# A change to a kernel

A Trainium2 kernel in raw Bass. Each change is traced through the code before it is run; then its result is given, and at the end why.

## The inputs

From the reference program:

~~~python
D_MODEL = 2048
BATCH = 1
SEQ = 256
DEPTH = 4
N_MIXERS = 4
N_SSD = (DEPTH + 3) // 4
N_FOX = (DEPTH + 2) // 4
N_MLA = (DEPTH + 1) // 4
N_S5 = DEPTH // 4
ALPHA = (2.0 * DEPTH) ** 0.25
BETA = (8.0 * DEPTH) ** -0.25
LN_EPS = 1e-5
RMS_EPS = 1e-6
Q_BLOCK = 128
SSD_EXPAND = 2
SSD_D_INNER = SSD_EXPAND * D_MODEL
SSD_HEADDIM = 64
SSD_HEADS = SSD_D_INNER // SSD_HEADDIM
SSD_GROUPS = 8
SSD_STATE = 128
SSD_CONV = 4
SSD_CHUNK = 128
SSD_CONV_DIM = SSD_D_INNER + 2 * SSD_GROUPS * SSD_STATE
SSD_IN_DIM = SSD_D_INNER + SSD_CONV_DIM + SSD_HEADS
DT_PROJ_SCALE = 0.1
FOX_HEADS = 16
FOX_HEAD_DIM = D_MODEL // FOX_HEADS
FOX_WIDTH = FOX_HEADS * FOX_HEAD_DIM
FOX_IN_DIM = 4 * FOX_WIDTH + FOX_HEADS
FGATE_PROJ_SCALE = 0.1
MLA_HEADS = 16
MLA_Q_RANK = 512
MLA_KV_RANK = 512
MLA_NOPE = 128
MLA_ROPE = 64
MLA_V = 128
MLA_WIDTH = MLA_HEADS * MLA_V
MLA_IN_DIM = MLA_Q_RANK + MLA_KV_RANK + MLA_ROPE + MLA_WIDTH
ROPE_BASE = 10000.0
S5_WIDTH = D_MODEL
S5_GROUP = 16
def setup_inputs(seed=0):
    out = dict(first_inputs(seed))
    for name, value in second_inputs(seed + 1).items():
        if name != "x":
            out[name + "_2"] = value
    return out
def setup_inputs(seed=0):
    import zlib
    import numpy as np
    out = dict(_drawn_inputs(seed))
    spreads = {}
    factors = {'ssd_conv_b': 5.59,
     'ssd_norm_w': 8.0,
     'mla_q_norm': 8.0,
     'mla_kv_norm': 8.0,
     's5_lambda_re': 64.0,
     's5_lambda_im': 64.0,
     's5_log_step': 64.0,
     's5_b_re': 64.0,
     's5_b_im': 64.0,
     's5_c_re': 64.0,
     's5_c_im': 64.0,
     's5_d': 6.666,
     's5_w_glu': 2.892,
     's5_b_glu': 8.0,
     'g_mix_2': 3.149,
     'diff_lambda_2': 4.531,
     'diff_subln_2': 5.566,
     'g_cross_2': 8.0,
     'g_mem_2': 8.0,
     'g_ffn_2': 4.094,
     'conv_b_2': 28.654,
     'g_final_2': 7.703}
    for name, (base, spread) in spreads.items():
        noise = np.random.default_rng([zlib.crc32(name.encode()), seed]).standard_normal(out[name].shape)
        drawn = base * np.exp(spread * noise) if base else spread * noise
        out[name] = jnp.asarray(drawn.astype(out[name].dtype))
    for name, factor in factors.items():
        out[name] = (out[name] * factor).astype(out[name].dtype)
    return out
~~~

## The kernel

This version passes the check below. Parts that the changes do not touch are left out, as marked.

~~~python
from contextlib import ExitStack
import numpy as np
import concourse.bass as bass
from concourse import mybir
F32 = mybir.dt.float32
F32R = mybir.dt.float32r
I32 = mybir.dt.int32
ACT = mybir.ActivationFunctionType
ALU = mybir.AluOpType
AX = mybir.AxisListType
P = 128
T = 256
TT = T // P
D = 2048
KC = D // P
N = 512
SLOT = 4 * N
RAWS = 2
PARTS = 4
LEAD = 3
# ... lines 21 to 24 left out
SSD_GROUPS, SSD_HEADS, SSD_INNER = 8, 64, 4096
# ... lines 26 to 29 left out
FOX_SLOT = SSD_GROUPS * 16 + 1
MLA_SLOT = FOX_SLOT + 4 * 20 + 1
S5_SLOT = MLA_SLOT + 9 + 4 * 12
CKV_SLOT = S5_SLOT + 64
MIX_SLOT = CKV_SLOT + 8
CROSS_SLOT = MIX_SLOT + 8 * 12
FFN_SLOT = CROSS_SLOT + 8
# ... lines 37 to 39 left out
    at = [0]
# ... lines 41 to 214 left out
class At:
    def __init__(self, first, step=0, it=None):
        self.first, self.step, self.it = first, step, it
    def plus(self, k):
        return At(self.first + k, self.step, self.it)
    def half(self):
        assert self.step % 2 == 0
        return At(self.first // 2, self.step // 2, self.it)
    def times(self, k):
        return At(self.first * k, self.step * k, self.it)
    def value(self):
        return self.first if self.it is None else self.it * self.step + self.first
def wait(engine, sem, at, k=0):
    at = at.plus(k) if isinstance(at, At) else At(at + k)
    if at.it is not None:
        assert at.step + at.first > 0
        engine.wait_ge(sem, at.value())
    elif at.first > 0:
        engine.wait_ge(sem, at.first)
class Claims:
# ... lines 235 to 242 left out
    def claim(self, pair):
        if self.it is None:
            self.used[pair] += 1
            return At(self.used[pair] - 1)
        self.local[pair] += 1
        return At(self.used[pair] - self.start * self.step[pair] + self.local[pair] - 1, self.step[pair], self.it)
# ... lines 249 to 251 left out
def program(nc, a, keep):
# ... lines 253 to 256 left out
    acc = sb("acc", [P, TT, D])
    XH = sb("XH", [P, KC, T], F32R)
    XL = sb("XL", [P, KC, T], F32R)
    raw = sb("raw", [P, RAWS, SLOT])
    WH = sb("WH", [P, PARTS, SLOT], F32R)
    WL = sb("WL", [P, PARTS, SLOT], F32R)
# ... lines 263 to 405 left out
    bank = [banks[:, i, :] for i in range(8)]
# ... lines 407 to 411 left out
    raw_loaded = [sem(f"raw_loaded{i}") for i in range(RAWS)]
    hi_ready = sem("hi_ready")
    lo_ready = sem("lo_ready")
    slots_used = sem("slots_used")
    free = [sem("pair0_free"), sem("pair1_free")]
# ... lines 417 to 419 left out
    src_ready = sem("src_ready")
# ... lines 421 to 423 left out
    half_done = sem("half_done")
# ... lines 425 to 484 left out
    headl_ready = sem("headl_ready")
# ... lines 486 to 551 left out
    def slot_width(n):
        r = n.first + n.step - MIX_SLOT
        if not 0 <= r < CROSS_SLOT - MIX_SLOT:
            return SLOT
        return 4 * 384 if r < 8 or (r - 8) % 12 < 8 else 2 * N
    EARLY = {x + LEAD for x in (FOX_SLOT, MLA_SLOT, S5_SLOT, MIX_SLOT, CROSS_SLOT, FFN_SLOT)}
    def split_high(act, n, early=False):
        if n.it is None and (n.first >= SLOTS or (n.first in EARLY and not early)):
            return
        wait(act, raw_loaded[n.first % RAWS], n.half().times(16), 16)
        wait(act, slots_used, n, 1 - PARTS)
        at = slice(0, slot_width(n))
        nc.scalar.activation(WH[:, n.first % PARTS, at], raw[:, n.first % RAWS, at], ACT.Copy).then_inc(hi_ready, 1)
    def split_low(dve, n, early=False):
        if n.it is None and (n.first >= SLOTS or (n.first in EARLY and not early)):
            return
        wait(dve, hi_ready, n, 1)
# ... lines 569 to 574 stand in the diff
        place = n.first % PARTS
        wh = WH[:, place, 0:chunks * width].rearrange("p (k n) -> p k n", k=chunks)
        wl = WL[:, place, 0:chunks * width].rearrange("p (k n) -> p k n", k=chunks)
        lo, hi = cols or (0, width)
        for k in only or range(chunks):
            for tt in tts:
                out = pairs[pair][tt][:, lo:hi]
                at = slice(tt * P, tt * P + P)
                start, stop = first and k == 0, last and k == chunks - 1
# ... lines 584 to 586 left out
        if done:
            ins.then_inc(slots_used, 1)
    def products_across(pe, n, pair, s, ks=range(4)):
        wait(pe, lo_ready, n, 1)
        place = n.first % PARTS
        wh = WH[:, place, :].rearrange("p (k n) -> p k n", k=4)
        wl = WL[:, place, :].rearrange("p (k n) -> p k n", k=4)
        for k in ks:
            for c in range(4):
                out = banks[:, 2 * pair + c // 2, (c % 2) * T:(c % 2) * T + T]
                at = slice(c * P, c * P + P)
                start, stop = s == 0 and k == 0 and c % 2 == 0, s == 3 and k == 3 and c % 2 == 1
                nc.tensor.matmul(out, wh[:, k, at], XH[:, 4 * s + k, :], start=start, stop=False)
                nc.tensor.matmul(out, wl[:, k, at], XH[:, 4 * s + k, :], start=False, stop=False)
                ins = nc.tensor.matmul(out, wh[:, k, at], XL[:, 4 * s + k, :], start=False, stop=stop)
        if ks[-1] == 3:
            ins.then_inc(slots_used, 1)
# ... lines 604 to 626 stand in the diff
        return ins
    def first_products(pe, claims, n, width, pair, i, source):
        wait(pe, free[pair], claims.claim(pair))
        for s in range(3):
            pe.wait_ge(xl_ready, 8 * i + s + 1)
            products(pe, n.plus(s), 4, width, pair, s == 0, False, k0=4 * s, tts=(0,), done=False)
        turn_groups(pe, i, source, 4, 6)
        for s in range(3):
            pe.wait_ge(xl_ready, 8 * i + 4 + s + 1)
            products(pe, n.plus(s), 4, width, pair, s == 0, False, k0=4 * s, tts=(1,))
            if s < 2:
                turn_groups(pe, i, source, 6 + s, 7 + s)
        pe.wait_ge(xl_ready, 8 * i + 8)
        products(pe, n.plus(3), 4, width, pair, False, True, k0=12)
    def add_half(dve, slot, tt, c):
        if tt == 0:
            half_count[0] += 1
            dve.wait_ge(half_done, half_count[0])
        else:
            dve.wait_ge(slots_used, slot + c + 1)
        at = acc[:, tt, c * N:c * N + N]
        ins = nc.vector.tensor_tensor(at, at, bank[c][:, :], ALU.add)
        if c % 2:
            ins.then_inc(free[c // 2], 1)
# ... lines 651 to 653 left out
    def add_out(dve, n, c, pair):
        wait(dve, slots_used, n, c + 1)
        for tt in range(TT):
            at = acc[:, tt, c * N:c * N + N]
            ins = nc.vector.tensor_tensor(at, at, pairs[pair][tt][:, :], ALU.add)
        ins.then_inc(free[pair], 1)
    def evacuate(act, dst, pair, n, width=N):
        wait(act, slots_used, n, 1)
        for tt in range(TT):
            ins = nc.scalar.activation(dst[:, tt, 0:width], pairs[pair][tt][:, 0:width], ACT.Copy)
        ins.then_inc(free[pair], 1)
# ... lines 665 to 669 left out
    def narrow_products(pe, n, out):
        wait(pe, lo_ready, n, 1)
        place = n.first % PARTS
        wh = WH[:, place, :].rearrange("p (k n) -> p k n", k=KC)
        wl = WL[:, place, :].rearrange("p (k n) -> p k n", k=KC)
# ... lines 675 to 678 left out
        ins.then_inc(slots_used, 1)
    def turn_groups(pe, i, source, lo, hi):
        for q in range(lo, hi):
# ... lines 682 to 685 left out
            else:
                pe.wait_ge(src_ready, 4 * turn_after[i] + 2 * tt + c // 8 + 1)
            wait(pe, xl_ready, 8 * i + q - 3)
            for k in range(4):
                ins = nc.tensor.transpose(bank[4 + q % 4][:, k * P:k * P + P],
                                          source[:, tt, (c + k) * P:(c + k + 1) * P], ident)
            ins.then_inc(xt_done, 1)
    def turn_high(act, i, lo=0, hi=8):
        for q in range(lo, hi):
            tt, c = q // 4, 4 * (q % 4)
            if i == 5:
                act.wait_ge(slots_used, CKV_SLOT + 2 * (q % 4) + 2)
# ... lines 698 to 700 left out
    def turn_low(dve, i, lo=0, hi=8):
        for q in range(lo, hi):
            tt, c = q // 4, 4 * (q % 4)
            dve.wait_ge(xh_ready, 8 * i + q + 1)
            at = (slice(None), slice(c, c + 4), slice(tt * P, tt * P + P))
            nc.vector.tensor_tensor(XL[at], bank[4 + q % 4][:, :].rearrange("p (k t) -> p k t", k=4),
                                    XH[at].bitcast(F32), ALU.subtract).then_inc(xl_ready, 1)
    def scale_residual(dve):
        for tt in range(TT):
            nc.vector.tensor_scalar(acc[:, tt, :], acc[:, tt, :], ALPHA, None, ALU.mult)
        dve.drain()
    turn_after = {0: 0, 1: 0, 2: 1, 3: 2, 4: 3, 5: 5, 6: 6, 7: 7}
    HALVES = [(tt, slice(h * D // 2, (h + 1) * D // 2)) for tt in range(TT) for h in range(2)]
    def statistics(dve, source, c):
# ... lines 715 to 743 stand in the diff
        split_high(act, At(slot + 2 + LEAD))
        if i is not None:
            turn_high(act, i, 2, 4)
        split_high(act, At(slot + 3 + LEAD))
        if i is not None:
            split_high(act, At(slot + 4 + LEAD), True)
            turn_high(act, i, 4, 8)
    def aggregate(dve, tt, of=stats):
# ... lines 752 to 754 left out
    def layer_norm(r):
        def norm(dve, tt):
# ... lines 757 to 760 left out
            for at in halves:
                nc.vector.scalar_tensor_tensor(acc[:, tt, at], acc[:, tt, at], mv[:, tt, 0:1], gain[:, at],
                                               ALU.subtract, ALU.mult)
            dve.drain()
            dve.wait_ge(pow_done, ask("pow"))
            for at in halves:
                nc.vector.scalar_tensor_tensor(acc[:, tt, at], acc[:, tt, at], powout[:, tt:tt + 1], offs[:, at],
                                               ALU.mult, ALU.add).then_inc(src_ready, 1)
        return norm
    def rms_norm(r, source, target):
        def norm(dve, tt, of=stats):
            aggregate(dve, tt, of)
            one = slice(tt, tt + 1)
# ... lines 774 to 779 left out
            for t, at in HALVES:
                if t == tt:
                    nc.vector.scalar_tensor_tensor(target[:, tt, at], source[:, tt, at], powout[:, one], gain[:, at],
                                                   ALU.mult, ALU.mult).then_inc(src_ready, 1)
        return norm
    def power(pool, count, lo=0, hi=TT):
# ... lines 786 to 795 stand in the diff
    for r in range(1, 10):
        loads += 32 if r in LAYER_NORMS else 16
        norm_count[r] = loads
    def load_norm(pool, r):
        if r > 1:
            pool.wait_ge(src_ready, 4 * (r - 1))
# ... lines 802 to 804 left out
    def ssd_tensor(pe, claims):
# ... lines 806 to 828 left out
        def group(g, n, first):
            if first:
                first_products(pe, claims, n, 256, 0, 0, acc)
            else:
                wait(pe, free[0], claims.claim(0))
# ... lines 834 to 840 left out
            wait(pe, free[1], claims.claim(1))
# ... lines 842 to 846 left out
            wait(pe, free[0], claims.claim(0))
# ... lines 848 to 852 left out
            for k in range(6):
                for tt in range(TT):
                    source = natx[:, tt, k * P:k * P + P] if k < 4 else natbc[:, tt, (k - 4) * P:(k - 3) * P]
                    ins = nc.tensor.transpose(bank[4 + k // 2][:, (k % 2) * T + tt * P:(k % 2) * T + tt * P + P],
                                              source, ident)
# ... lines 858 to 891 left out
        last_products(pe, claims, FOX_SLOT - 4, 1, acc)
    def ssd_scalar(act):
# ... lines 894 to 964 left out
        wait(act, slots_used, FOX_SLOT - 4)
        high_out(At(SSD_GROUPS - 1))
        last_splits(act, FOX_SLOT - 4, 1)
    def nwg(g, k):
        if g.it is None:
            return nw[:, 4 * g.first + k:4 * g.first + k + 1]
        return nw[:, bass.ds(g.it * 4 + (4 * g.first + k), 1)]
    def ssd_vector(dve):
        dve.wait_ge(params_loaded, 16 * 5)
        nc.vector.tensor_scalar(hrow[:, :], hrow[:, :], 0.5, None, ALU.mult)
        def time_steps(n):
            wait(dve, slots_used, n, 1)
# ... lines 977 to 983 left out
            nc.vector.scalar_tensor_tensor(acsT, acsT, -1.0, t2, ALU.add, ALU.subtract)
# ... lines 985 to 987 left out
            nc.vector.tensor_tensor(t3, t3, acsT, ALU.subtract)
# ... lines 989 to 1004 left out
        def heads(x, g, lo=0, n=E8):
            if g.it is None:
# ... lines 1007 to 1012 left out
        def low_out(g):
            wait(dve, yh_ready, g, 1)
            for k in range(4):
                ins = nc.vector.scalar_tensor_tensor(
                    YL[:, k, :], bank[6 + k // 2][:, (k % 2) * T:(k % 2) * T + T], nwg(g, k),
                    YH[:, k, :].bitcast(F32), ALU.mult, ALU.subtract)
            ins.then_inc(yl_ready, 1)
        def seg(g, k):
# ... lines 1021 to 1024 left out
            for e in range(4):
                h = 4 * half + e
                ins = nc.vector.tensor_scalar(decay[:, k % 2, e, :], arow[:, h, c * P:c * P + P],
                                              acsg[:, c, h:h + 1], 0.0, ALU.subtract, ALU.min)
# ... lines 1029 to 1034 left out
        def group(g, n, first):
# ... lines 1036 to 1045 left out
            if g.it is None:
                xs = slice(4 * g.first, 4 * g.first + 4)
                bc = slice(32 + g.first, 48, 8)
# ... lines 1049 to 1144 left out
        last_out(dve, FOX_SLOT - 4, 1, layer_norm(1))
    def load_decay_rows(pool, g):
        if g.it is None:
# ... lines 1148 to 1163 left out
    MLA_HEAD, MIX_HEAD, CROSS_HEAD = 16, 32, 48
# ... lines 1165 to 1169 left out
    def pick(at):
        return slice(at.first, at.first + 1) if at.it is None else bass.ds(at.value(), 1)
# ... lines 1172 to 1177 left out
        for j, at in enumerate((0, K_AT[kind])):
# ... lines 1179 to 1185 left out
    def scores(pe, m, kind):
# ... lines 1187 to 1190 left out
        for c in range(2 if kind == "diff" else 1):
            rows = slice(64 * c, 64 * c + 64) if kind == "diff" else slice(0, P)
            for q, lo, keys in ((0, 0, P), (1, P, T)):
                at = slice(q * P, q * P + P)
                out = bank[5 + c][:, lo:lo + keys]
                ins = nc.tensor.matmul(out, qk[rows, 0, at], qk[rows, 1, 0:keys], start=True, stop=kind != "mla")
# ... lines 1197 to 1199 left out
    def turn_probs(pe, m, kind):
        if kind == "diff":
            wait(pe, mixed_ready, m, 1 - MIX_HEAD)
# ... lines 1203 to 1208 left out
    def values(pe, m, p, kind):
        wait(pe, probT_ready, m, 1)
        wait(pe, headl_ready, m)
# ... lines 1212 to 1217 left out
        for tt in range(TT):
            ins = nc.tensor.transpose(bank[7][:, T + tt * P:T + tt * P + P], yh[:, tt, :], ident)
        ins.then_inc(headT_done, 1)
    def head_to_sbuf(act, m, p, pair, n, kind):
        wait(act, slots_used, n, 1)
        wait(act, head_ready, m, -1)
        for tt in range(TT):
            ins = nc.scalar.activation(nat[:, p, tt, 0:WIDTH[kind]], pairs[pair][tt][:, 0:WIDTH[kind]], ACT.Copy)
        ins.then_inc(free[pair], 1)
# ... lines 1227 to 1250 left out
    def logits(dve, m, kind):
        if kind == "fox":
            dve.drain()
            for q, lo, keys in ((0, 0, P), (1, P, T)):
                nc.vector.scalar_tensor_tensor(
                    bias[:, lo:lo + keys], mask[:, lo:lo + keys], cumq[:, q, pick(m)],
                    cumk[:, pick(m), 0:keys].rearrange("p h t -> p (h t)"), ALU.add, ALU.subtract)
# ... lines 1258 to 1261 left out
        else:
            added = toep[:, pick(m.plus(-MIX_HEAD)), :].rearrange("p h t -> p (h t)")
            if kind == "diff" and m.it is None:
# ... lines 1265 to 1278 left out
    def mix_maps(dve, m):
# ... lines 1280 to 1287 left out
        for q, lo, keys in ((0, 0, P), (1, P, T)):
            ins = nc.vector.scalar_tensor_tensor(prob[:, lo:lo + keys], prob[:, lo:lo + keys], rsum[:, 0, q:q + 1],
                                                 prob2[:, lo:lo + keys], ALU.mult, ALU.subtract)
# ... lines 1291 to 1298 left out
    def head_output(dve, m, p, kind, place):
# ... lines 1300 to 1304 left out
        for tt in range(TT):
# ... lines 1306 to 1322 left out
        wait(dve, pow_done, m, 1 - MIX_HEAD + POWERS_BEFORE_MIX)
        for tt in range(TT):
            ins = nc.vector.tensor_scalar(yh[:, tt, :], yh[:, tt, :], powout[:, tt:tt + 1], None, ALU.mult)
        ins.then_inc(head_ready, 1)
    def head_low(dve, m, place, kind):
        wait(dve, headh_ready, m, 1)
        nc.vector.scalar_tensor_tensor(YL[:, place, :], bank[7][:, T:2 * T],
                                       subg[:, 0:1] if kind == "diff" else HEAD_SCALE[kind],
                                       YH[:, place, :].bitcast(F32), ALU.mult, ALU.subtract).then_inc(headl_ready, 1)
    def fox_tensor(pe, claims):
# ... lines 1333 to 1341 left out
        def body(m, n, first):
            o = 0
            for h in range(4):
                pair, p = h % 2, h % 2
                before, two = not (first and h == 0), not (first and h < 2)
                if first and h == 0:
                    first_products(pe, claims, n, N, pair, 1, acc)
                else:
                    wait(pe, free[pair], claims.claim(pair))
# ... lines 1351 to 1368 left out
                if h == 1 and not first:
                    o = 4
                    wait(pe, headl_ready, m)
                    for c in range(4):
                        out_products_of(pe, claims, n.plus(8), c, c % 2)
        body(At(0), At(FOX_SLOT), True)
        with pe.Fori(1, 4) as it:
            claims.loop(it, (4, 4))
# ... lines 1377 to 1397 stand in the diff
        if kind == "mla":
            dve.wait_ge(head_nat, m + 1)
# ... lines 1400 to 1409 stand in the diff
            act.wait_ge(act_asked, served_act[0])
            nc.scalar.activation(f2[:, :], f2[:, :], ACT.Exp, scale=-1.0)
            act.drain()
            nc.scalar.activation(f3[:, :], f2[:, :], ACT.Ln, bias=1.0).then_inc(act_done, 1)
        def body(m, n, first):
# ... lines 1415 to 1433 left out
        body(At(0), At(FOX_SLOT), True)
        with act.Fori(1, 4) as it:
            body(At(0, 4, it), At(FOX_SLOT - 3, 20, it), False)
        last_heads_scalar(act, FOX_HEADS - 1, "fox", MLA_SLOT - 4, 2)
    def fox_vector(dve):
        def forget_gates(n):
            dve.wait_ge(params_loaded, 16 * 6)
            wait(dve, slots_used, n, 1)
# ... lines 1442 to 1448 left out
            nc.vector.scalar_tensor_tensor(lf[:, :], lf[:, :], -1.0, f2[:, :], ALU.add, ALU.subtract)
# ... lines 1450 to 1452 left out
            nc.vector.tensor_tensor(f3[:, :], f3[:, :], lf[:, :], ALU.subtract)
            dve.drain()
            nc.vector.scalar_tensor_tensor(lf[:, :], f1[:, :], 0.0, f3[:, :], ALU.min, ALU.subtract)
# ... lines 1456 to 1497 left out
        body(At(0), At(FOX_SLOT), True)
        with dve.Fori(1, 4) as it:
            body(At(0, 4, it), At(FOX_SLOT - 3, 20, it), False)
        last_heads_vector(dve, FOX_HEADS - 1, "fox", MLA_SLOT - 4, 2, layer_norm(2))
# ... lines 1502 to 1504 left out
    def mla_tensor(pe, claims):
        first_products(pe, claims, At(MLA_SLOT), N, 0, 2, acc)
        wait(pe, free[1], claims.claim(1))
        for s in range(4):
            products(pe, At(MLA_SLOT + 4 + s), 4, N, 1, s == 0, s == 3, k0=4 * s)
        narrow_products(pe, At(MLA_SLOT + 8), bank[5][:, 0:T])
        pe.wait_ge(kpe_rows, 1)
        for tt in range(TT):
# ... lines 1513 to 1523 left out
        for tt in range(TT):
# ... lines 1525 to 1527 left out
        def up(n, m, pair):
            wait(pe, free[pair], claims.claim(pair))
            products(pe, n, 4, 448, pair, True, True, LH, LL, cols=(0, 192), done=False)
            products(pe, n, 4, 448, pair, True, True, LH, LL, k0=4, cols=(192, 448))
        def body(m, n, first):
# ... lines 1533 to 1538 left out
            wait(pe, free[1], claims.claim(1))
# ... lines 1540 to 1563 left out
            if not first:
                wait(pe, headl_ready, m)
# ... lines 1566 to 1578 left out
            turn_head(pe, m)
            up(o.plus(1), m, 1)
            values(pe, m.plus(1), 1, "mla")
            turn_qk(pe, m.plus(2), 0, "mla")
        body(At(MLA_HEAD), At(MLA_SLOT + 9), True)
        with pe.Fori(1, 4) as it:
# ... lines 1585 to 1596 stand in the diff
        nc.scalar.activation(cossin[:, 1, :, :], ang[:, :, :], ACT.Sin)
        nc.scalar.activation(cossin[:, 0, :, :], ang[:, :, :], ACT.Sin, scale=0.5).then_inc(act_done, 1)
        act.wait_ge(par_loaded, 16)
        nc.scalar.activation(tmp5[:, TMP, :], par5[:, LSTEP, :], ACT.Exp).then_inc(step_ready, 1)
        for j in range(2):
            for s in range(4):
                split_high(act, At(MLA_SLOT + 4 * j + s + LEAD))
            evacuate(act, lat[:, j, :, :], j, At(MLA_SLOT + 4 * j + 3))
        split_high(act, At(MLA_SLOT + 8 + LEAD))
# ... lines 1606 to 1648 left out
        body(At(MLA_HEAD), At(MLA_SLOT + 9), At(0), True)
# ... lines 1650 to 1653 left out
        with act.Fori(1, 4) as it:
            body(At(MLA_HEAD, 4, it), At(MLA_SLOT + 5, 12, it), At(0, 1, it), False)
        head_high(act, At(MIX_HEAD - 3), 1, "mla")
        exponentials(act, At(MIX_HEAD - 2), "mla")
        last_heads_scalar(act, MIX_HEAD - 1, "mla", S5_SLOT - 4, 3)
    def rotate(source, lo, target):
        x1, x2 = source[:, :, lo:lo + 32], source[:, :, lo + 32:lo + 64]
# ... lines 1661 to 1666 left out
        nc.vector.tensor_tensor(target[:, :, 0:32], target[:, :, 0:32], rt[:, :, 0:32], ALU.subtract)
        return nc.vector.tensor_tensor(target[:, :, 32:64], target[:, :, 32:64], rt[:, :, 32:64], ALU.add)
    def mla_vector(dve):
# ... lines 1670 to 1672 left out
        for tt in range(TT):
# ... lines 1674 to 1680 left out
        for s in range(8):
            split_low(dve, At(MLA_SLOT + s + LEAD))
# ... lines 1683 to 1689 left out
        dve.wait_ge(slots_used, MLA_SLOT + 9)
        nc.vector.tensor_copy(kpeT[:, :], bank[5][0:64, 0:T]).then_inc(kpe_rows, 1)
        split_low(dve, At(MLA_SLOT + 8 + LEAD))
# ... lines 1693 to 1708 left out
        for j in range(2):
            for tt in range(TT):
                dve.wait_ge(lath_ready, 2 * j + tt + 1)
                at = (slice(None), slice(4 * j, 4 * j + 4), slice(tt * P, tt * P + P))
                nc.vector.tensor_tensor(LL[at], bank[4 + 2 * j + tt][:, :].rearrange("p (k t) -> p k t", k=4),
                                        LH[at].bitcast(F32), ALU.subtract).then_inc(latl_ready, 1)
# ... lines 1715 to 1773 left out
        body(At(MLA_HEAD), At(MLA_SLOT + 9), At(0), True)
        with dve.Fori(1, 4) as it:
            body(At(MLA_HEAD, 4, it), At(MLA_SLOT + 5, 12, it), At(0, 1, it), False)
        m = At(MIX_HEAD - 2)
# ... lines 1778 to 1781 left out
        last_heads_vector(dve, MIX_HEAD - 1, "mla", S5_SLOT - 4, 3, layer_norm(3))
    def whole_turns(dve, x, k):
        nc.vector.tensor_scalar(k, x, 1 / TWO_PI, MAGIC, ALU.mult, ALU.add)
        dve.drain()
        nc.vector.tensor_scalar(k, k, MAGIC, None, ALU.subtract)
# ... lines 1787 to 1797 left out
    def s5_tensor(pe, claims):
        def across(i, ks=range(4)):
            pair, s = BLOCK5[i]
            if s == 0 and ks[0] == 0:
                wait(pe, free[pair], claims.claim(pair))
            if i >= 32 and ks[0] == 0:
                pe.wait_ge(y5l_ready, s + 1)
            products_across(pe, At(S5_SLOT + i), pair, s, ks)
# ... lines 1806 to 1844 left out
        turn_groups(pe, 3, acc, 4, 6)
        for i in range(4):
            pe.wait_ge(xl_ready, 28 + i + 1)
            across(i)
            if i < 2:
                turn_groups(pe, 3, acc, 6 + i, 7 + i)
# ... lines 1851 to 1867 left out
        def outs(j, i, swap=0):
            pe.wait_ge(o5l_ready, j + 1)
            for c in range(4):
                out_products_of(pe, claims, At(S5_SLOT + i), c, (c + swap) % 2)
        def gate(j, i, pair):
            wait(pe, free[pair], claims.claim(pair))
            for s in range(4):
                products_across(pe, At(S5_SLOT + i + s), pair, s)
# ... lines 1876 to 1886 left out
    def s5_scalar(act):
# ... lines 1888 to 1930 left out
        def keep_z(b):
            act.wait_ge(slots_used, n + 16 + 4 * b + 4)
            pair = b % 2
            nc.scalar.activation(z5[:, 4 * b:4 * b + 4, :].rearrange("p c t -> p (c t)"),
                                 banks[:, 2 * pair:2 * pair + 2, :].rearrange("p b n -> p (b n)"),
                                 ACT.Copy).then_inc(free[pair], 1)
# ... lines 1937 to 1939 left out
        act.wait_ge(slots_used, n + 4)
# ... lines 1941 to 1944 left out
        stack(0, (1, 4), range(16)).then_inc(free[0], 1)
        for c in range(CHUNKS5):
            if c == 14:
                act.wait_ge(slots_used, n + 32)
# ... lines 1949 to 1955 left out
            if 2 <= c < 8:
                if c % 2 == 0:
                    act.wait_ge(slots_used, n + 4 * b + 4)
                    stack(b, (0, 4), range(8))
                else:
                    stack(b, (0, 4), range(8, 16)).then_inc(free[b % 2], 1)
# ... lines 1962 to 1983 left out
        def glu(j, pair, last):
            nc.scalar.activation(tz5[:, :, :], z5[:, 4 * j:4 * j + 4, :], ACT.Tanh, scale=0.5).then_inc(ztanh_ready, 1)
            act.wait_ge(slots_used, n + last + 1)
# ... lines 1987 to 1989 left out
            ins.then_inc(free[pair], 1)
            act.drain().then_inc(gtanh5_ready, 1)
        def high_gated(j, last):
            act.wait_ge(o5_ready, j + 1)
            if last:
                act.wait_ge(slots_used, n + last)
# ... lines 1996 to 2018 left out
    def s5_vector(dve):
# ... lines 2020 to 2090 left out
        def lows(q):
            dve.wait_ge(y5h_ready, q + 1)
            at = (slice(None), slice(4 * q, 4 * q + 4), slice(None))
            nc.vector.tensor_tensor(XL[at], uy5[at], XH[at].bitcast(F32), ALU.subtract).then_inc(y5l_ready, 1)
# ... lines 2095 to 2132 left out
        def low_gated(j):
            dve.wait_ge(o5h_ready, j + 1)
            nc.vector.tensor_tensor(YL[:, :, :], q5[:, :, :], YH[:, :, :].bitcast(F32), ALU.subtract).then_inc(o5l_ready, 1)
# ... lines 2136 to 2154 left out
        slot = CKV_SLOT - 4
# ... lines 2156 to 2162 left out
        for tt in range(TT):
# ... lines 2164 to 2236 left out
    def s5_pool(pool):
        pool.wait_ge(src_ready, 12)
# ... lines 2239 to 2263 left out
    def memory_tensor(pe, claims):
        for j in range(2):
            wait(pe, free[j], claims.claim(j))
# ... lines 2267 to 2273 left out
        wait(pe, free[1], claims.claim(1))
# ... lines 2275 to 2282 left out
    def memory_scalar(act):
# ... lines 2284 to 2296 left out
        ins.then_inc(free[1], 1)
# ... lines 2298 to 2313 left out
        for tt in range(TT):
# ... lines 2315 to 2343 left out
    def mix_tensor(pe, claims):
        def body(m, n, kind, before, first):
            for h in range(2):
# ... lines 2347 to 2349 left out
                wait(pe, free[h], claims.claim(h))
# ... lines 2351 to 2366 left out
            if not first:
                wait(pe, headl_ready, m)
# ... lines 2369 to 2380 left out
    def mix_scalar(act):
# ... lines 2382 to 2395 left out
        with act.Fori(1, 3) as it:
            body(At(MIX_HEAD, 2, it), At(MIX_SLOT - 4, 12, it), "diff", "diff", False)
        body(At(MIX_HEAD + 6), At(MIX_SLOT + 32), "flat", "diff", False)
        with act.Fori(4, 8) as it:
            body(At(MIX_HEAD, 2, it), At(MIX_SLOT - 4, 12, it), "flat", "flat", False)
        last_heads_scalar(act, CROSS_HEAD - 1, "flat", CROSS_SLOT - 4, 6, 2)
    def mix_vector(dve):
# ... lines 2403 to 2423 left out
        body(At(MIX_HEAD), At(MIX_SLOT), "diff", "diff", True)
        with dve.Fori(1, 3) as it:
            body(At(MIX_HEAD, 2, it), At(MIX_SLOT - 4, 12, it), "diff", "diff", False)
        body(At(MIX_HEAD + 6), At(MIX_SLOT + 32), "flat", "diff", False)
        with dve.Fori(4, 8) as it:
            body(At(MIX_HEAD, 2, it), At(MIX_SLOT - 4, 12, it), "flat", "flat", False)
        asked["pow"] += 6
        last_heads_vector(dve, CROSS_HEAD - 1, "flat", CROSS_SLOT - 4, 6, rms_norm(7, acc, src), 2)
# ... lines 2432 to 2437 left out
    def cross_tensor(pe, claims):
        first_products(pe, claims, At(CROSS_SLOT), N, 0, 6, src)
# ... lines 2440 to 2460 left out
        wait(pe, free[1], claims.claim(1))
# ... lines 2462 to 2476 left out
        last_products(pe, claims, CROSS_SLOT + 4, 7, src)
    def cross_scalar(act):
        for s in range(4):
            split_high(act, At(CROSS_SLOT + s + LEAD))
        evacuate(act, nat[:, 0, :, :], 0, At(CROSS_SLOT + 3))
# ... lines 2482 to 2493 left out
        last_splits(act, CROSS_SLOT + 4, 7)
    def cross_vector(dve):
        for s in range(4):
            split_low(dve, At(CROSS_SLOT + s + LEAD))
# ... lines 2498 to 2514 left out
        for tt in range(TT):
# ... lines 2516 to 2518 left out
        ins.then_inc(free[1], 1)
        dve.drain().then_inc(co_nat, 1)
        dve.wait_ge(coh_ready, 1)
        for b in range(2):
            nc.vector.tensor_tensor(YL[:, 2 * b:2 * b + 2, :].rearrange("p h t -> p (h t)"), bank[4 + b][:, :],
                                    YH[:, 2 * b:2 * b + 2, :].bitcast(F32).rearrange("p h t -> p (h t)"), ALU.subtract)
        dve.drain().then_inc(col_ready, 1)
        last_out(dve, CROSS_SLOT + 4, 7, rms_norm(8, acc, src))
    FF_BLOCKS = DFF // N
    def ffn_tensor(pe, claims):
        def turn_block(source, b):
            for k in range(4):
                for tt in range(TT):
                    ins = nc.tensor.transpose(bank[b + k // 2][:, (k % 2) * T + tt * P:(k % 2) * T + tt * P + P],
                                              source[:, tt, k * P:k * P + P], ident)
# ... lines 2534 to 2537 left out
        def body(i, n, first):
            if first:
                first_products(pe, claims, n, N, 0, 7, src)
            else:
                wait(pe, free[0], claims.claim(0))
# ... lines 2543 to 2551 left out
            else:
                wait(pe, free[1], claims.claim(1))
# ... lines 2554 to 2557 left out
            if not first:
                for c in range(1, 4):
                    out_products_of(pe, claims, n.plus(4), c, 1 - c % 2)
                wait(pe, free[1], claims.claim(1))
# ... lines 2562 to 2564 left out
        body(At(0), At(FFN_SLOT), True)
        with pe.Fori(1, FF_BLOCKS) as it:
            claims.loop(it, (3, 3))
            body(At(0, 1, it), At(FFN_SLOT - 4, 12, it), False)
# ... lines 2569 to 2571 left out
        last_products(pe, claims, SLOTS - 4, None, None)
    def ffn_scalar(act):
# ... lines 2574 to 2596 left out
        body(At(0), At(FFN_SLOT), True)
        with act.Fori(1, FF_BLOCKS) as it:
            body(At(0, 1, it), At(FFN_SLOT - 4, 12, it), False)
        high(At(FF_BLOCKS - 1))
        last_splits(act, SLOTS - 4, None)
    def ffn_vector(dve):
# ... lines 2603 to 2610 left out
        def low(i):
            wait(dve, fh_ready, i, 1)
            nc.vector.tensor_tensor(YL[:, :, :], hh[:, :, :], YH[:, :, :].bitcast(F32), ALU.subtract).then_inc(fl_ready, 1)
        def body(i, n, first):
            dve.drain()
            at = i.times(4)
            at = slice(0, 4) if at.it is None else bass.ds(at.value(), 4)
# ... lines 2618 to 2651 left out
        body(At(0), At(FFN_SLOT), True)
        with dve.Fori(1, FF_BLOCKS) as it:
            body(At(0, 1, it), At(FFN_SLOT - 4, 12, it), False)
        hidden(At(FF_BLOCKS - 1))
        low(At(FF_BLOCKS - 1))
        last_out(dve, SLOTS - 4, None, rms_norm(9, acc, src))
    block = keep.enter_context(nc.Block())
    @block.sync
    def _(sp):
        for tt in range(TT):
            sp.dma_start(acc[:, tt, :], a["x"][tt * P:tt * P + P, :]).then_inc(x_loaded[tt], 16)
        for s in range(RAWS):
            sp.dma_start(raw[:, s, :], a["stream"][s]).then_inc(raw_loaded[s], 16)
        with sp.Fori(1, SLOTS // RAWS) as it:
            for s in range(RAWS):
                sp.wait_ge(lo_ready, it * RAWS + (s + 1 - RAWS))
                sp.dma_start(raw[:, s, :], a["stream"][bass.ds(it * RAWS + s, 1), :, :].rearrange("s p n -> (s p) n")).then_inc(raw_loaded[s], 16)
        sp.wait_ge(lo_ready, SLOTS - RAWS)
        sp.dma_start(raw[:, (SLOTS - 1) % RAWS, :], a["stream"][SLOTS - 1]).then_inc(raw_loaded[(SLOTS - 1) % RAWS], 16)
        for tt in range(TT):
            sp.wait_ge(src_ready, 32 + 2 * tt + 2)
# ... lines 2673 to 2675 left out
    def _(pool):
        pool.dma_start(con[:, :], a["con"]).then_inc(params_loaded, 16)
        pool.dma_start(hrow[:, :], a["ssd_rows"].rearrange("o h -> (o h)").partition_broadcast(P)).then_inc(params_loaded, 16)
        pool.dma_start(hcol[:, :], a["ssd_cols"]).then_inc(params_loaded, 16)
        pool.dma_start(cw[:, :, :], a["ssd_taps"]).then_inc(params_loaded, 16)
        pool.dma_start(nw[:, :], a["ssd_norm"]).then_inc(params_loaded, 16)
        load_norm(pool, 1)
# ... lines 2683 to 2689 stand in the diff
        pool.wait_ge(cum_stored, 16)
# ... lines 2691 to 2697 stand in the diff
        pool.dma_start(par5, a["s5_par"]).then_inc(par_loaded, 16)
        served_pool[0] += 1
        power(pool, served_pool[0], 0, 4)
        s5_powers(pool)
        pool.wait_ge(headl_ready, MIX_HEAD)
        pool.dma_start(d5[:, :], a["s5_d"]).then_inc(s5_loaded, 16)
        pool.dma_start(bg5[:, :], a["s5_bglu"]).then_inc(s5_loaded, 16)
        nc.gpsimd.memset(bs5[:, :, :, :, :].rearrange("p x j s i -> p (x j s i)"), 0.0)
# ... lines 2706 to 2721 stand in the diff
    @block.scalar
    def _(act):
        turn_high(act, 0, 0, 4)
        for n in range(LEAD):
            split_high(act, At(n))
# ... lines 2727 to 2762 left out
    def _(pe):
        claims = Claims()
        turn_groups(pe, 0, acc, 0, 4)
# ... lines 2766 to 2785 left out
~~~

## The check

Each version is built for the chip and then run in the instruction-level simulator with its race detector on. The run must end, and the outputs must be finite and agree with the reference within bounds. A version can fail by a data race, a semaphore race, a deadlock, NaN or inf, wrong values, a read of memory that it has not written, or a refusal by the build. The simulator fills memory that was never written with NaN and refuses most reads of bytes that still belong to an earlier tile.

## Change 1, to the kernel above

~~~diff
--- before.py
+++ after.py
@@ -569,6 +569,14 @@
         at = slice(0, slot_width(n))
         nc.vector.tensor_tensor(WL[:, n.first % PARTS, at], raw[:, n.first % RAWS, at],
                                 WH[:, n.first % PARTS, at].bitcast(F32), ALU.subtract).then_inc(lo_ready, 1)
+    def first_lows(pool, slot, r):
+        pool.wait_ge(src_ready, 4 * (r - 1) + 2)
+        for n in range(slot, slot + 2):
+            pool.wait_ge(hi_ready, n + 1)
+            pool.wait_ge(lo_ready, n)
+            at = slice(0, slot_width(At(n)))
+            nc.gpsimd.tensor_tensor(WL[:, n % PARTS, at], raw[:, n % RAWS, at], WH[:, n % PARTS, at].bitcast(F32),
+                                    ALU.subtract).then_inc(lo_ready, 1)
     def products(pe, n, chunks, width, pair, first, last, xh=XH, xl=XL, k0=0, cols=None, done=True, only=None,
                  tts=range(TT)):
         wait(pe, lo_ready, n, 1)
@@ -604,23 +612,29 @@
     def out_products_of(pe, claims, n, c, pair, chunks=4, first=0):
         wait(pe, free[pair], claims.claim(pair))
         products(pe, n.plus(c), chunks, N, pair, True, True, YH, YL, k0=first)
-    def last_products(pe, claims, slot, i, source, chunks=4):
+    def begin_half(pe, claims, slot, chunks, begun, c, upto):
+        if begun[c] == 0 and c % 2 == 0:
+            wait(pe, free[c // 2], claims.claim(c // 2))
+        half_products(pe, At(slot + c), chunks, bank[c][:, :], 0, range(begun[c], upto))
+        begun[c] = upto
+    def last_products(pe, claims, slot, i, source, chunks=4, begun=(0, 0, 0, 0)):
         for tt in range(TT):
             for c in range(4):
-                if c % 2 == 0:
+                if c % 2 == 0 and (tt or not begun[c]):
                     wait(pe, free[c // 2], claims.claim(c // 2))
-                half_products(pe, At(slot + c), chunks, bank[c][:, :], tt).then_inc(slots_used if tt else half_done, 1)
+                rest = range(0 if tt else begun[c], chunks)
+                half_products(pe, At(slot + c), chunks, bank[c][:, :], tt, rest).then_inc(slots_used if tt else half_done, 1)
                 if tt == 1 and c == 2 and i is not None:
                     turn_groups(pe, i, source, 0, 2)
         if i is not None:
             turn_groups(pe, i, source, 2, 4)
-    def half_products(pe, n, chunks, out, tt):
+    def half_products(pe, n, chunks, out, tt, ks):
         wait(pe, lo_ready, n, 1)
         place = n.first % PARTS
         wh = WH[:, place, 0:chunks * N].rearrange("p (k n) -> p k n", k=chunks)
         wl = WL[:, place, 0:chunks * N].rearrange("p (k n) -> p k n", k=chunks)
         at = slice(tt * P, tt * P + P)
-        for k in range(chunks):
+        for k in ks:
             nc.tensor.matmul(out, YH[:, k, at], wh[:, k, :], start=k == 0, stop=False)
             nc.tensor.matmul(out, YH[:, k, at], wl[:, k, :], start=False, stop=False)
             ins = nc.tensor.matmul(out, YL[:, k, at], wh[:, k, :], start=False, stop=k == chunks - 1)
@@ -715,29 +729,30 @@
         dve.drain()
         for tt in range(TT):
             nc.vector.bn_stats(stats[:, tt, c, :], source[:, tt, c * N:c * N + N])
-    def last_out(dve, slot, i, norm):
-        split_low(dve, At(slot + LEAD))
+    def last_out(dve, slot, i, norm, begun=False):
+        if not begun:
+            split_low(dve, At(slot + LEAD))
         for c in range(4):
             add_half(dve, slot, 0, c)
         norm(dve, 0)
         add_half(dve, slot, 1, 0)
-        split_low(dve, At(slot + 1 + LEAD))
         if i is not None:
             turn_low(dve, i, 0, 2)
         add_half(dve, slot, 1, 1)
-        split_low(dve, At(slot + 2 + LEAD))
         if i is not None:
             turn_low(dve, i, 2, 4)
-        split_low(dve, At(slot + 3 + LEAD))
         add_half(dve, slot, 1, 2)
         add_half(dve, slot, 1, 3)
         norm(dve, 1)
         if i is not None:
             turn_low(dve, i, 4, 6)
+            dve.wait_ge(lo_ready, slot + 3 + LEAD)
+            split_low(dve, At(slot + 3 + LEAD))
             split_low(dve, At(slot + 4 + LEAD), True)
             turn_low(dve, i, 6, 8)
-    def last_splits(act, slot, i):
-        split_high(act, At(slot + LEAD))
+    def last_splits(act, slot, i, begun=False):
+        if not begun:
+            split_high(act, At(slot + LEAD))
         split_high(act, At(slot + 1 + LEAD))
         if i is not None:
             turn_high(act, i, 0, 2)
@@ -786,10 +801,12 @@
         wait(pool, pow_asked, count)
         nc.gpsimd.tensor_tensor(powout[:, lo:hi], powin[:, lo:hi], con[:, C_NHALF:C_NHALF + hi - lo],
                                 ALU.pow).then_inc(pow_done, 1)
-    def norm_powers(pool):
+    def norm_powers(pool, slot=None, r=None):
         for tt in range(TT):
             served_pool[0] += 1
             power(pool, served_pool[0], tt, tt + 1)
+            if tt == 0 and slot is not None:
+                first_lows(pool, slot, r)
     LAYER_NORMS = (1, 2, 3, 5)
     norm_count = {}
     loads = 0
@@ -1377,21 +1394,33 @@
             body(At(0, 4, it), At(FOX_SLOT - 3, 20, it), False)
             claims.end(3)
         last_heads_tensor(pe, claims, FOX_HEADS - 1, "fox", MLA_SLOT - 4, 2, acc)
-    def last_heads_tensor(pe, claims, m, kind, slot, i, source, chunks=4):
+    def last_heads_tensor(pe, claims, m, kind, slot, i, source, chunks=4, begun=None):
+        begun = begun or [0, 0, 0, 0]
+        def begin(c, upto):
+            begin_half(pe, claims, slot, chunks, begun, c, upto)
         turn_head(pe, At(m - 1))
         turn_qk(pe, At(m), m % 2, kind)
+        if chunks == 4:
+            pe.wait_ge(headl_ready, m - 1)
+            begin(0, 2)
         scores(pe, At(m), kind)
+        pe.wait_ge(headl_ready, m)
+        begin(0, chunks - 1)
+        begin(1, chunks - 1)
         turn_probs(pe, At(m), kind)
+        begin(2, chunks - 1)
         values(pe, At(m), m % 2, kind)
+        begin(3, chunks - 1)
         turn_head(pe, At(m))
         pe.wait_ge(headl_ready, m + 1)
-        last_products(pe, claims, slot, i, source, chunks)
+        last_products(pe, claims, slot, i, source, chunks, begun)
     def last_heads_scalar(act, m, kind, slot, i, places=4):
         place = m % places
         head_high(act, At(m - 1), (m - 1) % places, kind)
+        split_high(act, At(slot + LEAD))
         exponentials(act, At(m), kind)
         head_high(act, At(m), place, kind)
-        last_splits(act, slot, i)
+        last_splits(act, slot, i, True)
     def last_heads_vector(dve, m, kind, slot, i, norm, places=4):
         place = m % places
         head_low(dve, At(m - 1), (m - 1) % places, kind)
@@ -1400,10 +1429,11 @@
             rotate(nat[:, m % 2, :, :], 128, qpe).then_inc(rope_ready, 1)
         qk_to_sbuf(dve, At(m), kind)
         logits(dve, At(m), kind)
+        split_low(dve, At(slot + LEAD))
         probs_to_sbuf(dve, At(m), kind)
         head_output(dve, At(m), m % 2, kind, place)
         head_low(dve, At(m), place, kind)
-        last_out(dve, slot, i, norm)
+        last_out(dve, slot, i, norm, True)
     def fox_scalar(act):
         def forget_gates():
             served_act[0] += 1
@@ -1585,12 +1615,16 @@
             claims.loop(it, (5, 4))
             body(At(MLA_HEAD, 4, it), At(MLA_SLOT + 5, 12, it), False)
             claims.end(3)
-        m = At(MIX_HEAD - 2)
+        m, begun = At(MIX_HEAD - 2), [0, 0, 0, 0]
         scores(pe, m, "mla")
         turn_head(pe, m.plus(-1))
+        wait(pe, headl_ready, m, -1)
+        begin_half(pe, claims, S5_SLOT - 4, 4, begun, 0, 1)
+        begin_half(pe, claims, S5_SLOT - 4, 4, begun, 1, 1)
         turn_probs(pe, m, "mla")
+        begin_half(pe, claims, S5_SLOT - 4, 4, begun, 2, 1)
         values(pe, m, 0, "mla")
-        last_heads_tensor(pe, claims, MIX_HEAD - 1, "mla", S5_SLOT - 4, 3, acc)
+        last_heads_tensor(pe, claims, MIX_HEAD - 1, "mla", S5_SLOT - 4, 3, acc, 4, begun)
     def mla_scalar(act):
         served_act[0] += 1
         act.wait_ge(act_asked, served_act[0])
@@ -2683,7 +2717,7 @@
         pool.wait_ge(params_loaded, 80)
         ssd_pool(pool)
         pool.dma_start(fcol[:, :], a["fox_bias"]).then_inc(params_loaded, 16)
-        norm_powers(pool)
+        norm_powers(pool, FOX_SLOT, 1)
         load_norm(pool, 2)
         pool.wait_ge(gate_rows, 1)
         pool.dma_start(cum_dram, cumT[:, :]).then_inc(cum_stored, 16)
@@ -2691,7 +2725,7 @@
         pool.wait_ge(cum_done, 1)
         pool.dma_start(cumk[:, 2:FOX_HEADS, :].rearrange("p h t -> p (h t)"),
                        cum_dram[2:FOX_HEADS, :].rearrange("h t -> (h t)").partition_broadcast(P)).then_inc(cumk_loaded, 16)
-        norm_powers(pool)
+        norm_powers(pool, MLA_SLOT, 2)
         load_norm(pool, 3)
         pool.dma_start(angi[:, :], a["positions"]).then_inc(params_loaded, 16)
         pool.dma_start(latw[:, :], a["lat_w"].rearrange("o h -> (o h)").partition_broadcast(P)).then_inc(params_loaded, 16)
@@ -2706,16 +2740,16 @@
         nc.gpsimd.memset(cs5[:, :, :, :, :].rearrange("p x j n i -> p (x j n i)"), 0.0)
         nc.gpsimd.memset(halfpi[:, :], np.pi / 2)
         pool.drain().then_inc(zeroed, 1)
-        norm_powers(pool)
+        norm_powers(pool, S5_SLOT, 3)
         s5_pool(pool)
         pool.wait_ge(bs_ready, 16)
         pool.wait_ge(csel_ready, 16)
         load_norm(pool, 4)
         memory_pool(pool)
         mix_pool(pool)
-        norm_powers(pool)
+        norm_powers(pool, CROSS_SLOT, 7)
         load_norm(pool, 8)
-        norm_powers(pool)
+        norm_powers(pool, FFN_SLOT, 8)
         load_norm(pool, 9)
         pool.dma_start(fw[:, :, :], a["ff_taps"]).then_inc(fw_loaded, 16)
         norm_powers(pool)
~~~

### Trace

1. The diff, hunk by hunk.
   - `first_lows`: GpSimd reads `raw` and `WH`, writes `WL` for slots `slot` and `slot+1`; it waits on `src_ready`, `hi_ready`, `lo_ready` and increments `lo_ready`.
   - `begin_half`, `last_products`, `half_products`: part of the tt=0 products into banks 0 to 3 can start early, with the claims on `free[0]` and `free[1]` moved.
   - `last_out`, `last_splits`: the lows of `slot+1+LEAD` and `slot+2+LEAD` leave VectorE; the low of `slot+3+LEAD` moves behind `turn_low(dve, i, 4, 6)`; the split of `slot+LEAD` becomes optional.
   - `norm_powers`: `first_lows` is placed between the two powers.
   - `last_heads_tensor`, `_scalar`, `_vector`: early chunks on PE, and the split of `slot+LEAD` moves earlier.
   - `mla_tensor`: three early one-chunk pieces.
   - Pool program: five `norm_powers` calls get a slot and an r.

2. `first_lows` at the first boundary, with F = `FOX_SLOT` = 8*16+1 = 129, slot = 125, r = 1. `pool.wait_ge(src_ready, 2)` needs norm tt=0. `layer_norm` increments `src_ready` as it writes halves, and `load_norm` counts four per norm, so tt=0 gives 2. Norm tt=0 needs only the first power, which is served before `first_lows`. The wait can be met.

3. Do the two producers of `lo_ready` stay ordered? VectorE's `split_low(dve, At(slot + LEAD))` is slot 128 and brings the count to 129. Pool waits `lo_ready` 129 for slot 129, then 130 for slot 130, and leaves 131. VectorE waits `lo_ready, slot + 3 + LEAD` = 131 before slot 131. Every increment has its predecessor ordered before it, so no value is ambiguous.

4. Is `WL[n % PARTS]` free when Pool writes? Slot 129 reuses place 1 of slot 125. ScalarE's `wait(act, slots_used, n, 1 - PARTS)` needs 126, which is the completion of slot 125, and Pool waits `hi_ready` 130 behind it. The same holds for slot 130 with 127. Pool touches only SBUF here. Closed.

5. Can Pool's slots arrive? ScalarE runs `split_high(129)`, `turn_high(0,2)`, `split_high(130)`. PE gives `slots_used` 126 and 127 at tt=1, c=0 and c=1, and turns groups 0 and 1 after c=2. Those need `free[0]` and `free[1]` from the tt=0 `add_half` calls, which VectorE issues before its norm. Pool finishes both slots and then serves the second power, so norm tt=1 ends.

6. Raw buffers: SP loads slot n after `lo_ready >= n - 1`. Slot 131 needs 130 and slot 132 needs 131. Pool supplies both, so ScalarE's `split_high(131)` and early `split_high(132)` can run without VectorE's low of 131. ScalarE then reaches `turn_high(act, i, 4, 8)`.

7. Does the new place of the low of slot 131 suit PE? VectorE after norm tt=1 has this order:
   `turn_low(dve, i, 4, 6)`
   `dve.wait_ge(lo_ready, slot + 3 + LEAD)`
   `split_low(dve, At(slot + 3 + LEAD))`.
   Here slot+3+LEAD = 125+6 = 131 = F+2. `turn_low` for q=4, i=1 waits `xh_ready` 8+4+1 = 13.
   - The 13th high belongs to ScalarE's `turn_high(1)` at q=4, which converts the transposes of group 4. Its own wait lines are left out, but its data come from `turn_groups(pe, 1, source, 4, 6)`.
   - Before that call, the new block's `first_products(pe, claims, n, N, pair, 1, acc)` on PE runs `for s in range(3)` with `products(pe, n.plus(s), ..., tts=(0,), done=False)`.
   - `products` opens with `wait(pe, lo_ready, n, 1)`: s=0 needs 130, s=1 needs 131, s=2 needs 132.
   - `lo_ready` stands at 131 after Pool. The 132nd increment is the low of slot 131, which VectorE issues only after `turn_low(4, 6)`.

8. The cycle: VectorE waits for `xh_ready` 13; ScalarE needs group 4 transposed; PE has not reached group 4 because it waits for `lo_ready` 132; that increment sits behind VectorE's wait. Could another source supply 132? `first_lows` covers `range(slot, slot + 2)` = 129, 130 only. The early split of 132 is also on VectorE, behind the same wait. Could PE have turned group 4 earlier? `last_products` turns only 0 to 2 and 2 to 4. The old order issued `split_low(slot + 3 + LEAD)` before `add_half(dve, slot, 1, 2)`, ahead of any wait on group 4, so the cycle is new. The Trainium skill's PSUM page describes the VectorE and ScalarE queues as strict FIFO and PE's MATMULs as starting in program order, so no queue steps past its blocked wait. If the omitted ScalarE wait were absent, q=4 would read a bank not yet transposed, which is no pass either; the preserved handshake `xt_done` makes the stall the expected form.

9. Early products, fox: m = 15. `headl_ready` 14 covers heads 12 and 13, places 0 and 1, and `begin(0, 2)` reads k=0,1. `headl_ready` 15 adds place 2, read up to `chunks - 1` = 3. Mix: m = 47, `headl_ready` 47 covers head 46 in place 0, and chunks-1 = 1. MLA: m = 30, `headl_ready` 29 covers head 28, and one chunk is read. All these chunks have been written.

10. Claims: `begin_half` claims only when `begun[c] == 0 and c % 2 == 0`, and `last_products` at tt=0 skips where `begun[c]` is nonzero. One claim per pair per half remains. Each `rest` is nonempty (k=3, or k=1 for mix), so `stop` and the `half_done` increment still happen. `start=k == 0` occurs once per bank. ssd, cross and ffn take the tuple of zeros, which is only read.

11. Moved split of `slot+LEAD`: ScalarE needs `slots_used` >= slot, met by the products before the last four slots. VectorE's low comes before `probs_to_sbuf`, and PE needs it only at `begin(3, ...)` after `values`. PE's wait on `headl_ready` m depends on `turn_head(m - 1)`, issued first. No cycle appears in those printed lines; the MLA evacuations lie in omitted lines, so that piece stays unverified.

12. Weighing: the cycle of step 8 lies on the path from ssd to fox, the first boundary reached, and depends on fixed program order rather than timing. The same `last_out` serves the later boundaries, but the run stops before them. No earlier race or illegal operand was found. The forecast is a deadlock.

Verdict before the run: it deadlocks (chance of passing: 4 in 100).

### Result

The version deadlocked.

~~~text
DeadlockException: Deadlock detected!
simulate(): machine quiescent with 35 timeline(s) still parked — deadlock:
  core 0 I-139: parked on SemWait { wait: SyncWait { sync_type: semaphore, id: 132, ant_name: Some("gate_rows"), wait_mode: sem_ge_imm, wait_value: Some(1), wait_reg: None }, receive_overhead_ns: 8 }
  core 0 I-17066: parked on SemWait { wait: SyncWait { sync_type: semaphore, id: 103, ant_name: Some("lo_ready"), wait_mode: sem_ge_reg, wait_value: None, wait_reg: Some("SP_tmp_61") }, receive_overhead_ns: 0 }
  core 0 I-3521: parked on SemWait { wait: SyncWait { sync_type: semaphore, id: 113, ant_name: Some("xh_ready"), wait_mode: sem_ge_imm, wait_value: Some(13), wait_reg: None }, receive_overhead_ns: 7 }
  core 0 I-7849: parked on SemWait { wait: SyncWait { sync_type: semaphore, id: 103, ant_name: Some("lo_ready"), wait_mode: sem_ge_imm, wait_value: Some(132), wait_reg: None }, receive_overhead_ns: 29 }
[cut]
~~~

## Trying a fix

Steps 7 and 8 found this. `xh_ready` 13 (I-3521) is VectorE's wait in `turn_low(dve, i, 4, 6)`. `lo_ready` 132 (I-7849) is PE's at s = 2 of `first_products`. The low of slot 131 must come before that `turn_low`.

~~~diff
--- before.py
+++ after.py
@@ -746,7 +746,7 @@
         norm(dve, 1)
         if i is not None:
-            turn_low(dve, i, 4, 6)
             dve.wait_ge(lo_ready, slot + 3 + LEAD)
             split_low(dve, At(slot + 3 + LEAD))
+            turn_low(dve, i, 4, 6)
             split_low(dve, At(slot + 4 + LEAD), True)
             turn_low(dve, i, 6, 8)
~~~

After `norm(dve, 1)` Pool has finished `first_lows`, since the second power follows it, so `lo_ready` 131 is reached. ScalarE splits slot 131 before `turn_high(act, i, 4, 8)`, so the low can run and PE gets 132 before it transposes group 4. The order of the increments is kept. The risk is a second fault in the early products of the later boundaries, above all MLA, whose left-out lines cannot be checked; a pass remains likely. Chance of passing: 82 in 100.

The patched version passed the check.

The run confirms the patched order and shows no second fault; it was not run on a chip. The patch cures the fault: the increment that PE waits for no longer stands behind VectorE's wait on `xh_ready` 13. The Pool lows and early products stay. It gives up only having the lows of groups 4 and 5 ahead of the low of slot 131. By the printed lines the wait and the `split_low` would also fit just before `norm(dve, 1)`, still under `if i is not None`, since `first_lows` does not need that norm; that order was not run.

## Why change 1 failed

The deciding rule comes from the code: an increment queued behind a wait that depends on it never comes. Before the change, `split_low(dve, At(slot + 3 + LEAD))` stood ahead of the tt = 1 additions of the last two column blocks, so no wait on group 4 preceded it. A chip would hang too: the Trainium skill's page on debugging hangs names unsatisfiable waits as a cause, and its PSUM page gives VectorE a strict FIFO. Not run on a chip.

The trace in hindsight. The forecast was right, and steps 7 and 8 decided it. One detail is off: step 2 gives `first_lows` slot 125, which is the slot of `last_out`; the call `norm_powers(pool, FOX_SLOT, 1)` hands it 129, as steps 3 and 8 use. Nothing in the argument rests on that slip. The patched version keeps the Pool lows, the early products and the moved claims, so its pass settles for the simulator the questions closed in steps 4, 9 and 10, and the MLA piece that step 11 left unverified. Steps 7 and 8 rested on left-out lines for ScalarE's wait before the high of group 4; the message does not print that wait among its uncut lines. Step 9's mix figures assume that the left-out tensor call passes two chunks.

To carry over. When a change moves a semaphore increment later on an in-order queue, check each wait it now follows: trace that wait back through the other engines and see whether any of them needs the moved increment's value first, as `first_products` needs `lo_ready` 132 before it turns group 4.
